# A change to a kernel

A Trainium2 kernel in raw Bass. Each change is traced through the code before it is run; then its result is given, and at the end why.

## The inputs

From the reference program:

~~~python
D_MODEL = 1024
BATCH = 1
SEQ = 256
DEPTH = 2
HEAD_DIM = 64
HGRN_WIDTH = D_MODEL // 4
HGRN_HEADS = HGRN_WIDTH // HEAD_DIM
HGRN_KEY_DIM = HEAD_DIM
HGRN_VAL_DIM = HEAD_DIM
HGRN_KEY_WIDTH = HGRN_HEADS * HGRN_KEY_DIM
HGRN_CHUNK = 64
ATTN_WIDTH = 3 * D_MODEL // 8
ATTN_HEADS = ATTN_WIDTH // HEAD_DIM
DILATED_PAIRS = ((128, 1), (512, 4), (2048, 16))
ATTN_BLOCK = 128
NUM_BUCKETS = 32
MAX_DISTANCE = 2048
SSM_WIDTH = D_MODEL - HGRN_WIDTH - ATTN_WIDTH
SSM_HEADS = SSM_WIDTH // HEAD_DIM
SSM_GROUPS = 2
SSM_STATE = 128
SSM_CONV = 4
SSM_CHUNK = 64
SSM_CONV_CH = SSM_WIDTH + 2 * SSM_GROUPS * SSM_STATE
MIX_WIDTH = HGRN_WIDTH + ATTN_WIDTH + SSM_WIDTH
IN_SIZES = (HGRN_KEY_WIDTH, HGRN_KEY_WIDTH, HGRN_WIDTH, HGRN_WIDTH, ATTN_WIDTH, ATTN_WIDTH, ATTN_WIDTH, SSM_WIDTH, SSM_CONV_CH, SSM_HEADS)
IN_COLS = 2 * HGRN_KEY_WIDTH + 2 * HGRN_WIDTH + 3 * ATTN_WIDTH + SSM_WIDTH + SSM_CONV_CH + SSM_HEADS
PEER_HEADS = 8
PEER_NKEYS = 128
PEER_DKEY = 128
def setup_inputs(seed=0):
    out = dict(first_inputs(seed))
    for name, value in second_inputs(seed + 1).items():
        if name != "x":
            out[name + "_2"] = value
    return out
def setup_inputs(seed=0):
    import zlib
    import numpy as np
    out = dict(_drawn_inputs(seed))
    spreads = {}
    factors = {'hgrn_norm_w': 6.446,
     'q_norm_w': 8.0,
     'k_norm_w': 8.0,
     'rel_bias': 3.554,
     'ssm_d': 5.503,
     'ssm_norm_w': 3.073,
     'ffn_norm_w': 8.0,
     'peer_w_query': 2.682,
     'peer_sub_keys': 2.692,
     'peer_down': 2.978,
     'peer_up': 2.681,
     'norm_mix_2': 4.598,
     'norm_ffn_2': 2.954,
     'norm_final_2': 8.21,
     'rg_conv_b_2': 3.059,
     'rg_b_a_2': 29.031,
     'rg_b_x_2': 22.028,
     'nsa_b_gate_2': 64.0,
     'nsa_pe_k_2': 64.0,
     'nsa_pe_v_2': 64.0}
    for name, (base, spread) in spreads.items():
        noise = np.random.default_rng([zlib.crc32(name.encode()), seed]).standard_normal(out[name].shape)
        drawn = base * np.exp(spread * noise) if base else spread * noise
        out[name] = jnp.asarray(drawn.astype(out[name].dtype))
    for name, factor in factors.items():
        out[name] = (out[name] * factor).astype(out[name].dtype)
    return out
~~~

## The kernel

This version passes the check below. Parts that the changes do not touch are left out, as marked.

~~~python
from contextlib import ExitStack
import numpy as np
import concourse.bass as bass
from concourse import mybir
F32 = mybir.dt.float32
U32 = mybir.dt.uint32
U8 = mybir.dt.uint8
ALU = mybir.AluOpType
ACT = mybir.ActivationFunctionType
AX = mybir.AxisListType
P = 128
T = 256
TT = T // P
D = 1024
KD = D // P
DEPTH = 2
HD = 64
SLOT = KD * 512
SLOTS = 3
EPS = 1e-6
U_I, U_G, U_Q, U_K, U_V, U_Z = 0, 256, 512, 896, 1280, 1664
AH = 6
SH = 6
SG = 2
PH = 8
TOPK = 16
NKEYS = 128
HYBRID_BLOCKS = 11
NSA_BLOCKS = 9
RG_BLOCKS_N = 7
STEPS_PEER = 128
STEPS_MLP = 32
RING = 4
NEG = -1.0e30
NUM_BUCKETS = 32
MAX_DISTANCE = 2048
NH = 16
NG = 4
NC = 15
ROWS = 64 * 3 + 384 + 6
COLS = 8 + 8 + 28 + 7
class Chain:
    def __init__(self, eng, sem):
        self.eng, self.sem, self.n = eng, sem, 0
    def add(self, ins):
        self.n += 1
        ins.then_inc(self.sem, 1)
    def sync(self):
        self.eng.wait_ge(self.sem, self.n)
    def link(self, ins):
        self.add(ins)
        self.sync()
def program(nc, I, out):
    ctx = ExitStack()
    with ctx:
        def sb(n, s, d=F32):
            return ctx.enter_context(nc.sbuf_tensor(n, s, d))
        ring = sb("weight_ring", [P, SLOTS * SLOT])
        X = sb("residual", [P, TT, D])
        HT = sb("hidden_T", [P, KD, T])
        arena = sb("arena", [P, 32768])
        ident = sb("identity", [P, P])
# ... lines 63 to 65 left out
        iota = sb("iota_row", [P, P])
        pcol = sb("column_params", [P, COLS])
        prow = sb("row_params", [P, ROWS])
        pdt = sb("dt_params", [SH, 4])
        lball = sb("lower_bounds", [P, DEPTH, 2])
        lb = sb("lower_bound_now", [P, 2, 2])
        subk = sb("sub_keys_T", [P, NKEYS])
        stat = sb("statistics", [P, 256])
        zrow = sb("zeros", [P, 512])
        bank = [ctx.enter_context(nc.psum_tensor(f"bank{i}", [P, 512], F32)) for i in range(8)]
        class Places:
            def __init__(self, at=0):
                self.at = at
            def __call__(self, *dims):
# ... lines 80 to 88 left out
        at = Places()
        QC, FC = at(512), at(512)
        U = at(TT, 2048)
        XC = at(7, T)
        DT = at(T)
        MIX = at(TT, D)
        MIXERS_AT = at.at
        GE, LC, BC, KEY = at(512), at(512), at(512), at(512)
        reset = at(512)
        EX = at(8, 512)
        QL, KL = at(2, 512), at(2, 512)
        AD = at(TT, 4, P)
        AX01 = at(4, P)
        OH, OS, GS = at(TT, 4, HD), at(TT, 4, HD), at(TT, 4, HD)
        at2 = Places(MIXERS_AT)
        TOEP = at2(AH, T)
        QK, SQ = at2(TT, 12, HD), at2(TT, 12, HD)
        QKT = at2(6, T)
        PR = at2(AH, 384)
        PT = at2(AH, 3, P)
        at3 = Places(MIXERS_AT)
        XV, XA = at3(7, T), at3(7, T)
        XS, XD = at3(TT, SH, HD), at3(TT, SH, HD)
        DEC = at3(SH, 384)
        SC = at3(SH, 384)
        GT = at3(SG, 384)
        ones, dtv, cum, tmp1, tmp2, tmp3, tmp4 = (at3(T) for _ in range(7))
        sel = at3(SH, P)
        YS, YQ, ZS = at3(TT, 384), at3(TT, 384), at3(TT, 384)
        at4 = Places()
        XN = at4(TT, D)
        JUNK = at4(TT, D)
        QT = at4(PH, T)
        S1 = at4(TT, 16, NKEYS)
        S2 = at4(TT, 16, NKEYS)
        V16, I16, I16F = at4(TT, 16, 16), at4(TT, 16, 16), at4(TT, 16, 16)
        CAND, CAND2 = at4(TT, PH, 256), at4(TT, PH, 256)
        TS, POS, PA, PB = at4(TT, PH, 16), at4(TT, PH, 16), at4(TT, PH, 16), at4(TT, PH, 16)
        N1, N2 = at4(TT, PH, 16), at4(TT, PH, 16)
        PAF, PBF = at4(TT, PH, 16), at4(TT, PH, 16)
        EQ = at4(TT, PH, 16, 16)
        at5 = Places(2 * TT * D)
        YG, XB, XR, RG_R, RG_I, RG_T, RG_V, RG_A = (at5(KD, T) for _ in range(8))
        rcol = at5(80)
# ... lines 133 to 135 left out
        ZC = at6(4, T)
        KS = at6(2, NG, T)
        VS = at6(2, TT, 256)
        GATE = at6(TT, 48)
        GV = at6(NH, 6)
        SB = at6(2, 800)
        PTN = at6(2, 1024)
        OA = at6(TT, D)
# ... lines 144 to 147 left out
        HID = at6(2, 2, 30)
        CBIAS = at6(4)
        KC = at6(60)
        VC = at6(4, HD)
        ncol = at6(16)
        nrow = at6(48 + D)
        WT = arena[:, :].rearrange("p (n t) -> p n t", t=T)
        scratch = ring[:, 2 * SLOT:3 * SLOT]
        IT = scratch[:, 0:768].rearrange("p (w t) -> p w t", t=T)
        OH1 = scratch[:, 768:768 + 1024].rearrange("p (s n) -> p s n", n=P)
        OH2 = scratch[:, 1792:1792 + 1024].rearrange("p (s n) -> p s n", n=P)
        act_g = scratch[:, 768:1280].rearrange("p (s n) -> p s n", n=T)
        act_c = scratch[:, 1280:2304].rearrange("p (s n) -> p s n", n=T)
        SST = stat[:, 0:24]
        names = (
            "block_loaded0 block_loaded1 block_loaded2 params_loaded sel_loaded gate_bank_free "
            "norm_squares norm_mean norm_root norm_scaled norm_turned norm_hidden "
            "proj_done proj_out_act proj_out_dve "
            "gate_exp forget_ready log_forget level_exponent level_decay level_qk level_scores level_kept "
# ... lines 167 to 170 left out
            "xs_turned xs_ready cum_rows decay_exponent decay_ready decayed_scores ssm_product z_silu ssm_mean ssm_root "
            "mix_turned mix_T out_added "
            "key_scores scores_copied gate_bent gate_exp_ready choice_ready choice_turned choice_T "
            "onehots_ready gates_product zeros_ready "
            "step_loaded0 step_loaded1 step_loaded2 step_loaded3 step_used hidden_ready hidden_act hidden_gated "
            "stream_added stage_done act_chain dve_chain pe_chain "
            "rg_gates rg_gate_act rg_half rg_tanh rg_root_in rg_root rg_state "
# ... lines 178 to 180 left out
        S = {n: ctx.enter_context(nc.semaphore(n)) for n in names}
        const_loaded = ctx.enter_context(nc.semaphore("const_loaded"))
        bias_product = ctx.enter_context(nc.semaphore("bias_product"))
        masks_ready = ctx.enter_context(nc.semaphore("masks_ready"))
        bounds_exp = ctx.enter_context(nc.semaphore("bounds_exp"))
        bounds_done = ctx.enter_context(nc.semaphore("bounds_done"))
        bias_ready = ctx.enter_context(nc.semaphore("bias_ready"))
        bias_stored = ctx.enter_context(nc.semaphore("bias_stored"))
        section_done = ctx.enter_context(nc.semaphore("section_done"))
        section_open = ctx.enter_context(nc.semaphore("section_open"))
        section_passed = ctx.enter_context(nc.semaphore("section_passed"))
        out_stored = ctx.enter_context(nc.semaphore("out_stored"))
        toep_dram = nc.dram_tensor("distance_bias_scratch", (AH, 384), F32, kind="Internal").ap()
        block = ctx.enter_context(nc.Block())
        def section_end(eng, n):
            eng.drain().then_inc(section_done, 1)
            eng.wait_ge(section_open, n + 1)
            eng.sem_inc(section_passed, 1)
        class Stages:
            def __init__(self, eng):
                self.eng, self.n = eng, 0
            def end(self):
                self.n += 1
                self.eng.drain().then_inc(S["stage_done"], 1)
                self.eng.wait_ge(S["stage_done"], 3 * self.n)
                self.eng.drain()
        @block.sync
        def _(sp):
            def dense(blocks, load):
                for b in range(blocks):
                    if b >= SLOTS:
                        sp.wait_ge(S["proj_done"], 2 * (b - SLOTS + 1))
                    s = b % SLOTS
                    sp.dma_start(ring[:, s * SLOT:(s + 1) * SLOT], load(b)).then_inc(S[f"block_loaded{s}"], 16)
            def stream(blocks, steps, load):
                sp.wait_ge(S["proj_done"], 2 * blocks)
                for r in range(RING):
                    sp.dma_start(ring[:, r * 2048:(r + 1) * 2048], load(r)).then_inc(S[f"step_loaded{r}"], 16)
                with sp.Fori(1, steps // RING) as it:
                    for r in range(RING):
                        sp.wait_ge(S["step_used"], it * RING + (r - RING + 1))
                        sp.dma_start(ring[:, r * 2048:(r + 1) * 2048], load(it * RING + r)).then_inc(
                            S[f"step_loaded{r}"], 16)
            def section_clear(n):
                sp.wait_ge(section_done, n * 3 + 3)
                sp.sem_inc(section_passed, 1)
                for name in names:
                    sp.sem_clear(S[name])
                sp.drain().then_inc(section_open, 1)
            for dst, name in ((ident, "c_ident"), (arena[:, 30300:31324].rearrange("p (l t) -> p l t", t=P), "c_masks"), (causal, "c_causal"), (anti, "c_anti"),
                              (iota, "c_iota"), (lball, "lower_bounds_in")):
                sp.dma_start(dst[:], I[name]).then_inc(const_loaded, 16)
            sp.dma_start(X[:], I["x"].rearrange("b (t p) d -> p (b t) d", p=P)).then_inc(const_loaded, 16)
            sp.dma_start(arena[0:NUM_BUCKETS + 1, 31600:31600 + AH], I["rel_bias_aug"]).then_inc(const_loaded, 16)
            sp.dma_start(arena[0:NUM_BUCKETS + 1, 31700:31700 + 384], I["c_bucket"]).then_inc(const_loaded, 16)
            sp.wait_ge(bias_ready, 1)
            sp.dma_start(toep_dram, arena[0:AH, 32200:32200 + 384]).then_inc(bias_stored, 16)
            sp.wait_ge(bias_stored, 16)
            with sp.Fori(0, DEPTH) as l:
                dense(HYBRID_BLOCKS, lambda b: I["dense_h"][l, b])
                stream(HYBRID_BLOCKS, STEPS_PEER, lambda i: I["experts"][l, i])
                section_clear(l)
            dense(RG_BLOCKS_N, lambda b: I["dense_rg"][b])
            stream(RG_BLOCKS_N, STEPS_MLP, lambda i: I["mlp"][0, i])
            section_clear(DEPTH)
            dense(NSA_BLOCKS, lambda b: I["dense_nsa"][b])
            stream(NSA_BLOCKS, STEPS_MLP, lambda i: I["mlp"][1, i])
            sp.wait_ge(S["final_out"], TT)
            sp.dma_start(out["y"].rearrange("b (t p) d -> p (b t) d", p=P), XN).then_inc(out_stored, 16)
            sp.wait_ge(out_stored, 16)
        @block.tensor
        def _(pe):
            mm = nc.tensor.matmul
            stages = Stages(pe)
            def turn(o, i, n=P):
                return nc.tensor.transpose(o, i, ident[0:n, 0:n])
            def norm(count):
                for tt in range(TT):
                    pe.wait_ge(S["norm_scaled"], count * TT + tt + 1)
                    for kq in range(2):
                        for k in range(4):
                            last = turn(bank[tt * 2 + kq][:, k * P:(k + 1) * P],
                                        XN[:, tt, (kq * 4 + k) * P:(kq * 4 + k + 1) * P])
                        last.then_inc(S["norm_turned"], 1)
# ... lines 265 to 329 left out
            def hybrid():
# ... lines 331 to 439 left out
                                      start=True, stop=True)
                            if h % 4 == 3:
                                last.then_inc(S["key_scores"], 1)
                pe.wait_ge(S["choice_ready"], 3)
                for w, src in enumerate((N1, N2, TS)):
                    for tt in range(TT):
                        last = turn(bank[w][:, tt * P:(tt + 1) * P], src[:, tt, :, :].rearrange("p a b -> p (a b)"))
                    last.then_inc(S["choice_turned"], 1)
                stages.end()
                with pe.Fori(0, T // 8) as it:
                    for half in range(2):
                        pe.wait_ge(S["onehots_ready"], it * 2 + (half + 1))
                        for j in range(4):
                            last = mm(bank[half][:, j * P:(j + 1) * P], OH1[:, half * 4 + j, :], OH2[:, half * 4 + j, :],
                                      start=True, stop=True)
                        last.then_inc(S["gates_product"], 1)
                stages.end()
                stream(STEPS_PEER)
            with pe.Fori(0, DEPTH) as l:
                hybrid()
                section_end(pe, l)
            stages.n = 0
# ... lines 462 to 478 left out
            pe.sem_inc(S["proj_done"], 2)
# ... lines 480 to 525 left out
            pe.sem_inc(S["proj_done"], 2)
# ... lines 527 to 586 left out
            norm(1)
            pe.wait_ge(S["norm_hidden"], 8)
            stream(STEPS_MLP)
        @block.scalar
        def _(act):
            A = nc.scalar.activation
            stages = Stages(act)
            chain = Chain(act, S["act_chain"])
            def norm(count):
                for tt in range(TT):
                    A(JUNK[:, tt, :], X[:, tt, :], ACT.Square, accum_out=SST[:, tt:tt + 1]).then_inc(S["norm_squares"], 1)
                act.wait_ge(S["norm_mean"], count + 1)
                A(SST[:, 4:6], SST[:, 2:4], ACT.Sqrt).then_inc(S["norm_root"], 1)
# ... lines 600 to 610 left out
            def hybrid(l):
# ... lines 612 to 666 left out
                for n in range(8):
                    act.wait_ge(S["key_scores"], n + 1)
                    h0, c = n // 2 % 2 * 4, n % 2
                    A(S1[:, n // 4, :, :].rearrange("p (h c) n -> p h c n", c=2)[:, h0:h0 + 4, c, :],
                      bank[n][:].rearrange("p (h n) -> p h n", h=4), ACT.Copy).then_inc(S["scores_copied"], 1)
                act.wait_ge(S["gate_bent"], 1)
                A(CAND[:, :, :, 0:16], TS[:], ACT.Exp).then_inc(S["gate_exp_ready"], 1)
                for w in range(3):
                    act.wait_ge(S["choice_turned"], w + 1)
                    A(IT[:, w, :], bank[w][:, 0:T], ACT.Copy).then_inc(S["choice_T"], 1)
                stages.end()
                act.sem_inc(S["gate_bank_free"], 2)
                with act.Fori(0, T // 8) as it:
                    for half in range(2):
                        act.wait_ge(S["gates_product"], it * 2 + (half + 1))
                        A(WT[:, :, bass.ds(it * 8 + half * 4, 4)], bank[half][:].rearrange("p (t n) -> p n t", t=4),
                          ACT.Copy).then_inc(S["gate_bank_free"], 1)
                stages.end()
                stream_act(STEPS_PEER, ACT.Gelu_apprx_tanh)
            def stream_act(steps, func):
                with act.Fori(0, steps // RING) as it:
                    for r in range(RING):
                        act.wait_ge(S["hidden_ready"], it * RING + (r + 1))
                        A(act_g[:, r % 2, :], bank[r % 2][:, 0:T], func).then_inc(S["hidden_act"], 1)
            with act.Fori(0, DEPTH) as l:
                hybrid(l)
                section_end(act, l)
            stages.n = 0
            act.dma_start(rcol, I["cols_rg"]).then_inc(S["params_loaded"], 16)
            norm(0)
            for b in range(2):
# ... lines 698 to 775 left out
        def _(dve):
            V = nc.vector
# ... lines 778 to 780 left out
            def bc(ap, shape):
                return ap.broadcast_to(shape)
            def norm(count, weights):
                dve.wait_ge(S["norm_squares"], 2 * count + 2)
                V.tensor_scalar(SST[:, 2:4], SST[:, 0:2], 1.0 / D, EPS, ALU.mult, ALU.add).then_inc(S["norm_mean"], 1)
                dve.wait_ge(S["norm_root"], count + 1)
                link(V.reciprocal(SST[:, 6:8], SST[:, 4:6]))
                for tt in range(TT):
                    V.tensor_scalar(XN[:, tt, :], X[:, tt, :], SST[:, 6 + tt:7 + tt], None, ALU.mult).then_inc(
                        S["norm_scaled"], 1)
                turned_out(S["norm_turned"], S["norm_hidden"], 4 * count, weights)
# ... lines 792 to 824 left out
            dve.wait_ge(bounds_done, 3)
            V.reciprocal(lo, lo).then_inc(bounds_done, 1)
            dve.wait_ge(bounds_done, 4)
            V.tensor_tensor(lball[:, 1, :], lball[:, 1, :], lo, ALU.mult).then_inc(bounds_done, 1)
            V.memset(lball[:, 0, :], 0.0).then_inc(bounds_done, 1)
            dve.wait_ge(bounds_done, 6)
            dve.wait_ge(masks_ready, 1)
            dve.wait_ge(bias_product, 1)
            V.tensor_copy(arena[0:AH, 32200:32200 + 384], bank[0][0:AH, 0:384]).then_inc(bias_ready, 1)
            dve.wait_ge(bias_ready, 1)
            def hybrid(l):
                V.memset(zrow[:], 0.0).then_inc(S["zeros_ready"], 1)
                dve.wait_ge(S["params_loaded"], 64)
                link(V.tensor_copy(lb[:, 0, :], lball[:, bass.ds(l, 1), :].rearrange("p a b -> p (a b)")))
                link(V.tensor_scalar(lb[:, 1, :], lb[:, 0, :], -1.0, 1.0, ALU.mult, ALU.add))
                norm(0, pcol[:, 0:8])
                out_half(0, FC)
# ... lines 842 to 1038 left out
                    add(V.max(V16[:, a, b, 0:8], S1[:, a, b, :]))
                sync()
                for a, b in rowsn:
                    add(V.match_replace(S2[:, a, b, :], V16[:, a, b, 0:8], S1[:, a, b, :], -3.0e38))
                    add(V.max_index(i16[:, a, b, 0:8], V16[:, a, b, 0:8], S1[:, a, b, :]))
                sync()
                for a, b in rowsn:
                    add(V.max(V16[:, a, b, 8:16], S2[:, a, b, :]))
                sync()
                for a, b in rowsn:
                    add(V.max_index(i16[:, a, b, 8:16], V16[:, a, b, 8:16], S2[:, a, b, :]))
                sync()
                add(V.tensor_copy(I16F[:], i16))
                for tt in range(TT):
# ... lines 1053 to 1060 left out
                    add(V.max(TS[:, a, b, 0:8], CAND[:, a, b, :]))
                sync()
                for a, b in rowsc:
                    add(V.match_replace(CAND2[:, a, b, :], TS[:, a, b, 0:8], CAND[:, a, b, :], -3.0e38))
                    add(V.max_index(pos[:, a, b, 0:8], TS[:, a, b, 0:8], CAND[:, a, b, :]))
                sync()
                for a, b in rowsc:
                    add(V.max(TS[:, a, b, 8:16], CAND2[:, a, b, :]))
                sync()
                for a, b in rowsc:
                    add(V.max_index(pos[:, a, b, 8:16], TS[:, a, b, 8:16], CAND2[:, a, b, :]))
                sync()
                N1f, N2f = N1[:].rearrange("p a b c -> p (a b) c"), N2[:].rearrange("p a b c -> p (a b) c")
                tsf = TS[:].rearrange("p a b c -> p (a b) c")
# ... lines 1075 to 1089 left out
                    V.tensor_reduce(n, eq, AX.X, ALU.add).then_inc(S["choice_ready"], 1)
# ... lines 1091 to 1094 left out
                link(V.reciprocal(stat[:, 32:48], SST[:, 0:16]))
                V.tensor_tensor(TS[:], ge, bc(stat[:, 32:48].rearrange("p (a b) -> p a b", a=2).unsqueeze(3), [P, 2, PH, 16]),
                                ALU.mult).then_inc(S["choice_ready"], 1)
                stages.end()
                with dve.Fori(0, T // 8) as it:
                    for half in range(2):
                        dve.wait_ge(S["gate_bank_free"], it * 2 + (half + 1))
                        for j in range(4):
                            t = it * 8 + (half * 4 + j)
                            V.tensor_scalar(OH1[:, half * 4 + j, :], iota[:], IT[:, 0, bass.ds(t, 1)], None, ALU.is_equal)
                            last = V.tensor_scalar(OH2[:, half * 4 + j, :], iota[:], IT[:, 1, bass.ds(t, 1)], IT[:, 2, bass.ds(t, 1)],
                                                   ALU.is_equal, ALU.mult)
                        last.then_inc(S["onehots_ready"], 1)
                stages.end()
                stream_dve(STEPS_PEER, True)
            def add_rows(first):
                n = 0
                for b in (first, first + 1):
                    for tt in range(TT):
                        dve.wait_ge(S["proj_done"], 2 * b + 1 + tt)
                        c0 = (b - first) * 512
                        n += 1
                        V.tensor_tensor(X[:, tt, c0:c0 + 512], X[:, tt, c0:c0 + 512], bank[4 + 2 * (b % 2) + tt][:],
                                        ALU.add).then_inc(S["out_added"], 1)
                    dve.wait_ge(S["out_added"], n)
                    dve.sem_inc(S["proj_out_dve"], 1)
# ... lines 1121 to 1129 left out
                    tt, c0 = o // 2, (o % 2) * 512
                    V.tensor_tensor(X[:, tt, c0:c0 + 512], X[:, tt, c0:c0 + 512], bank[4 + o][:], ALU.add).then_inc(
                        S["stream_added"], 1)
            with dve.Fori(0, DEPTH) as l:
                hybrid(l)
                section_end(dve, l)
            stages.n = 0
# ... lines 1137 to 1277 left out
def constants():
# ... lines 1279 to 1281 left out
    c["c_iota"] = np.tile(np.arange(P, dtype=np.float32), (P, 1))
# ... lines 1283 to 1308 left out
def blocks_of(w, n=512):
    rows, cols = w.shape
    pad = -cols % n
    if pad:
        w = np.concatenate([w, np.zeros((rows, pad), w.dtype)], 1)
    v = w.reshape(KD, P, (cols + pad) // n, n).transpose(2, 1, 0, 3)
    return v.reshape(-1, P, KD * n)
def by_column(v):
    return v.reshape(-1, P).T
def layouts(a):
# ... lines 1319 to 1323 left out
                             for l in range(DEPTH)])
    m["cols_h"] = np.stack([np.concatenate([
        by_column(a["attn_norm_w"][l]), by_column(a["ffn_norm_w"][l]),
        a["ssm_conv_w"][l].reshape(4, 7, P).transpose(2, 1, 0).reshape(P, 28), by_column(a["ssm_conv_b"][l])], 1) for l in range(DEPTH)])
    m["rows_h"] = np.concatenate([a["hgrn_norm_w"], a["q_norm_w"], a["k_norm_w"], a["ssm_norm_w"], a["ssm_d"]], 1)
    m["dts_h"] = np.stack([a["ssm_dt_bias"], a["ssm_a_log"]], 2)
    m["subk_h"] = a["peer_sub_keys"].transpose(0, 1, 3, 2).reshape(DEPTH, P, NKEYS)
    down = a["peer_down"].reshape(DEPTH, NKEYS, NKEYS, KD, P).transpose(0, 2, 4, 3, 1).reshape(DEPTH, NKEYS, P, D)
    up = a["peer_up"].reshape(DEPTH, NKEYS, NKEYS, D).transpose(0, 2, 1, 3)
    m["experts"] = np.concatenate([down, up], 3)
    gates = np.concatenate([a["rg_w_a_2"][0], a["rg_w_x_2"][0]], 2).reshape(D, 512)
    m["dense_rg"] = np.concatenate([blocks_of(a["rg_w_in_2"][0]), blocks_of(gates), blocks_of(a["rg_w_out_2"][0])])
    m["cols_rg"] = np.concatenate([
# ... lines 1337 to 1347 left out
    up = a["mlp_w_up_2"].reshape(2, KD, P, f, P).transpose(0, 3, 2, 1, 4).reshape(2, f, P, D)
    m["mlp"] = np.concatenate([up, a["mlp_w_down_2"].reshape(2, f, P, D)], 3)
    return {k: np.ascontiguousarray(v) for k, v in m.items()}
def kernel(**inputs):
# ... lines 1352 to 1355 left out
    ins = {n: nc.dram_tensor("in_" + n, a.shape, mybir.dt.from_np(a.dtype), kind="ExternalInput").ap() for n, a in arrays.items()}
    y = nc.dram_tensor("y_out", (1, T, D), F32, kind="ExternalOutput").ap()
# ... lines 1358 to 1361 left out
~~~

## The check

Each version is built for the chip and then run in the instruction-level simulator with its race detector on. The run must end, and the outputs must be finite and agree with the reference within bounds. A version can fail by a data race, a semaphore race, a deadlock, NaN or inf, wrong values, a read of memory that it has not written, or a refusal by the build. The simulator fills memory that was never written with NaN and refuses most reads of bytes that still belong to an earlier tile. The race detector takes semaphore waits and drains, with what follows from them, as order. Queue order serves between TensorE's matmuls and transposes, except in the row-tile case below; on another engine it does not order a compute instruction's write after an earlier compute instruction's read, whatever the distance. It also counts as data races, when nothing orders them, two engines on one PSUM bank and 32-partition quadrant, reads included; two matmuls from different row tiles of one tiling mode into one bank and quadrant; and two Pool instructions in which different Q7 cores both read or both write the same 16 partitions, the cores being counted from each operand's start partition. A wait on an engine's compute instruction covers its earlier compute instructions. Most reads of SBUF or PSUM bytes last written under another tensor's name are refused, padding included.

## Change 1, to the kernel above

~~~diff
--- before.py
+++ after.py
@@ -28,7 +28,6 @@
 HYBRID_BLOCKS = 11
 NSA_BLOCKS = 9
 RG_BLOCKS_N = 7
-STEPS_PEER = 128
 STEPS_MLP = 32
 RING = 4
 NEG = -1.0e30
@@ -38,7 +37,14 @@
 NG = 4
 NC = 15
 ROWS = 64 * 3 + 384 + 6
-COLS = 8 + 8 + 28 + 7
+COLS = 8 + 8 + 28 + 7 + 1
+DT_TOK = 192
+GT_TOK = T - DT_TOK
+HALF = NKEYS // 2
+GROUPS = DT_TOK // 8
+TILES = GT_TOK * PH * TOPK // P
+GBUF = 3
+PAIRS = NKEYS
 class Chain:
     def __init__(self, eng, sem):
         self.eng, self.sem, self.n = eng, sem, 0
@@ -72,6 +78,11 @@
         subk = sb("sub_keys_T", [P, NKEYS])
         stat = sb("statistics", [P, 256])
         zrow = sb("zeros", [P, 512])
+        fold = sb("fold_halves", [P, GT_TOK])
+        pack = sb("choice_pack", [P, 2, P])
+        picked = sb("choice_by_pair", [P, 2, TILES])
+        adot = sb("pair_dots", [P, 8])
+        cpair = sb("pair_weights", [P, 8])
         bank = [ctx.enter_context(nc.psum_tensor(f"bank{i}", [P, 512], F32)) for i in range(8)]
         class Places:
             def __init__(self, at=0):
@@ -118,15 +129,22 @@
         at4 = Places()
         XN = at4(TT, D)
         JUNK = at4(TT, D)
-        QT = at4(PH, T)
-        S1 = at4(TT, 16, NKEYS)
-        S2 = at4(TT, 16, NKEYS)
+        HACT = arena[:, 0:NKEYS * DT_TOK].rearrange("p (n t) -> p n t", t=DT_TOK)
+        OT = arena[:, 0:KD * DT_TOK].rearrange("p (k t) -> p k t", t=DT_TOK)
+        at4 = Places(HALF * DT_TOK)
+        CAND = at4(TT, PH, 256)
         V16, I16, I16F = at4(TT, 16, 16), at4(TT, 16, 16), at4(TT, 16, 16)
-        CAND, CAND2 = at4(TT, PH, 256), at4(TT, PH, 256)
         TS, POS, PA, PB = at4(TT, PH, 16), at4(TT, PH, 16), at4(TT, PH, 16), at4(TT, PH, 16)
         N1, N2 = at4(TT, PH, 16), at4(TT, PH, 16)
         PAF, PBF = at4(TT, PH, 16), at4(TT, PH, 16)
-        EQ = at4(TT, PH, 16, 16)
+        assert at4.at <= NKEYS * DT_TOK
+        at4 = Places(NKEYS * DT_TOK)
+        PAIR = at4(GBUF, 2 * D)
+        ACC, GX = at4(D), at4(D)
+        at4 = Places(NKEYS * DT_TOK)
+        S1 = at4(TT, 16, NKEYS)
+        QT = at4(PH, T)
+        EQ = Places(NKEYS * DT_TOK)(TT, PH, 16, 16)
         at5 = Places(2 * TT * D)
         YG, XB, XR, RG_R, RG_I, RG_T, RG_V, RG_A = (at5(KD, T) for _ in range(8))
         rcol = at5(80)
@@ -151,16 +169,15 @@
         VC = at6(4, HD)
         ncol = at6(16)
         nrow = at6(48 + D)
-        WT = arena[:, :].rearrange("p (n t) -> p n t", t=T)
         scratch = ring[:, 2 * SLOT:3 * SLOT]
-        IT = scratch[:, 0:768].rearrange("p (w t) -> p w t", t=T)
-        OH1 = scratch[:, 768:768 + 1024].rearrange("p (s n) -> p s n", n=P)
-        OH2 = scratch[:, 1792:1792 + 1024].rearrange("p (s n) -> p s n", n=P)
+        IT = scratch[:, 0:3 * DT_TOK].rearrange("p (w t) -> p w t", t=DT_TOK)
+        OH1 = scratch[:, 576:576 + 2048].rearrange("p (s t n) -> p s t n", s=2, n=P)
+        OH2 = scratch[:, 2624:2624 + 1024].rearrange("p (s t n) -> p s t n", s=2, n=HALF)
         act_g = scratch[:, 768:1280].rearrange("p (s n) -> p s n", n=T)
         act_c = scratch[:, 1280:2304].rearrange("p (s n) -> p s n", n=T)
         SST = stat[:, 0:24]
         names = (
-            "block_loaded0 block_loaded1 block_loaded2 params_loaded sel_loaded gate_bank_free "
+            "block_loaded0 block_loaded1 block_loaded2 params_loaded sel_loaded "
             "norm_squares norm_mean norm_root norm_scaled norm_turned norm_hidden "
             "proj_done proj_out_act proj_out_dve "
             "gate_exp forget_ready log_forget level_exponent level_decay level_qk level_scores level_kept "
@@ -171,7 +188,8 @@
             "xs_turned xs_ready cum_rows decay_exponent decay_ready decayed_scores ssm_product z_silu ssm_mean ssm_root "
             "mix_turned mix_T out_added "
             "key_scores scores_copied gate_bent gate_exp_ready choice_ready choice_turned choice_T "
-            "onehots_ready gates_product zeros_ready "
+            "onehots_ready gates_product zeros_ready hidden_kept gated routing_done pack_ready pack_moved "
+            "pair_loaded0 pair_loaded1 pair_loaded2 pair_dot pair_act pair_weight pair_added pair_rows down_done down_copied back_turned "
             "step_loaded0 step_loaded1 step_loaded2 step_loaded3 step_used hidden_ready hidden_act hidden_gated "
             "stream_added stage_done act_chain dve_chain pe_chain "
             "rg_gates rg_gate_act rg_half rg_tanh rg_root_in rg_root rg_state "
@@ -221,8 +239,18 @@
                         sp.wait_ge(S["step_used"], it * RING + (r - RING + 1))
                         sp.dma_start(ring[:, r * 2048:(r + 1) * 2048], load(it * RING + r)).then_inc(
                             S[f"step_loaded{r}"], 16)
+            def peer(blocks, load):
+                for i in range(PAIRS):
+                    r = i % RING
+                    if i < RING:
+                        sp.wait_ge(S["proj_done"], 2 * blocks - 2 + i // 2 * 2)
+                    elif i < PAIRS // 2 + RING:
+                        sp.wait_ge(S["hidden_ready"], 2 * (i - RING + 1))
+                    else:
+                        sp.wait_ge(S["step_used"], i - RING + 1 - PAIRS // 2)
+                    sp.dma_start(ring[:, r * 2048:(r + 1) * 2048], load(i)).then_inc(S[f"step_loaded{r}"], 16)
             def section_clear(n):
-                sp.wait_ge(section_done, n * 3 + 3)
+                sp.wait_ge(section_done, n * 4 + 4)
                 sp.sem_inc(section_passed, 1)
                 for name in names:
                     sp.sem_clear(S[name])
@@ -238,7 +266,7 @@
             sp.wait_ge(bias_stored, 16)
             with sp.Fori(0, DEPTH) as l:
                 dense(HYBRID_BLOCKS, lambda b: I["dense_h"][l, b])
-                stream(HYBRID_BLOCKS, STEPS_PEER, lambda i: I["experts"][l, i])
+                peer(HYBRID_BLOCKS, lambda i: I["experts"][l, i])
                 section_clear(l)
             dense(RG_BLOCKS_N, lambda b: I["dense_rg"][b])
             stream(RG_BLOCKS_N, STEPS_MLP, lambda i: I["mlp"][0, i])
@@ -440,21 +468,80 @@
                                       start=True, stop=True)
                             if h % 4 == 3:
                                 last.then_inc(S["key_scores"], 1)
+                pe.wait_ge(S["hidden_kept"], 2)
+                for k in range(KD):
+                    for rep in range(2):
+                        last = mm(bank[5 + k // 4][64 * rep:64 * rep + 64, (k % 4) * P:(k % 4 + 1) * P], HT[:, k, DT_TOK:T], ident[:],
+                                  start=True, stop=True)
+                last.then_inc(S["pair_rows"], 1)
+                peer()
+            def peer():
+                gate_bank = lambda n: bank[(2, 3, 4)[n % 3] if n < GROUPS else (2, 3, 0)[n % 3]]
+                def hidden(s):
+                    i = s // 2
+                    pe.wait_ge(S[f"step_loaded{i % RING}"], 16 * (i // RING + 1))
+                    pe.wait_ge(S["hidden_kept"], s + 1)
+                    w = ring[:, (i % RING) * 2048 + (s % 2) * 1024:(i % RING) * 2048 + (s % 2 + 1) * 1024]
+                    for k in range(KD):
+                        last = mm(bank[s % 2][:, 0:DT_TOK], w[:, k * P:(k + 1) * P], HT[:, k, 0:DT_TOK],
+                                  start=k == 0, stop=k == KD - 1)
+                    last.then_inc(S["hidden_ready"], 1)
+                def gates(n):
+                    pe.wait_ge(S["onehots_ready"], n + 1)
+                    if n >= 3:
+                        pe.wait_ge(S["gated"], n - 2)
+                    if n >= GROUPS:
+                        pe.wait_ge(S["hidden_kept"], NKEYS + 2)
+                    for j in range(8):
+                        last = mm(gate_bank(n)[:, j * HALF:(j + 1) * HALF], OH1[:, n % 2, j, :], OH2[:, n % 2, j, :],
+                                  start=True, stop=True)
+                    last.then_inc(S["gates_product"], 1)
+                def back(s):
+                    i = NKEYS // 2 + s // 2
+                    pe.wait_ge(S[f"step_loaded{i % RING}"], 16 * (i // RING + 1))
+                    w = ring[:, (i % RING) * 2048 + (s % 2) * 1024:(i % RING) * 2048 + (s % 2 + 1) * 1024]
+                    for k in range(KD):
+                        last = mm(bank[4 + k // 2][:, (k % 2) * DT_TOK:(k % 2 + 1) * DT_TOK], w[:, k * P:(k + 1) * P], HACT[:, s, :],
+                                  start=s == 0 and k % 2 == 0, stop=s == NKEYS - 1, skip_group_check=True)
+                    if s % 2:
+                        last.then_inc(S["step_used"], 1)
+                    return last
+                for s in range(48):
+                    hidden(s)
                 pe.wait_ge(S["choice_ready"], 3)
                 for w, src in enumerate((N1, N2, TS)):
-                    for tt in range(TT):
-                        last = turn(bank[w][:, tt * P:(tt + 1) * P], src[:, tt, :, :].rearrange("p a b -> p (a b)"))
-                    last.then_inc(S["choice_turned"], 1)
-                stages.end()
-                with pe.Fori(0, T // 8) as it:
-                    for half in range(2):
-                        pe.wait_ge(S["onehots_ready"], it * 2 + (half + 1))
-                        for j in range(4):
-                            last = mm(bank[half][:, j * P:(j + 1) * P], OH1[:, half * 4 + j, :], OH2[:, half * 4 + j, :],
-                                      start=True, stop=True)
-                        last.then_inc(S["gates_product"], 1)
-                stages.end()
-                stream(STEPS_PEER)
+                    turn(bank[2 + w][:, 0:P], src[:, 0, :, :].rearrange("p a b -> p (a b)"))
+                    turn(bank[2 + w][:, P:DT_TOK], src[0:DT_TOK - P, 1, :, :].rearrange("p a b -> p (a b)"),
+                         DT_TOK - P).then_inc(S["choice_turned"], 1)
+                for s in range(48, HALF):
+                    hidden(s)
+                n = 0
+                for s in range(HALF, NKEYS):
+                    hidden(s)
+                    while n < GROUPS and s >= HALF + 1 + int(2.45 * n):
+                        gates(n)
+                        n += 1
+                pe.wait_ge(S["gated"], GROUPS)
+                for s in range(HALF):
+                    back(s)
+                    while n < 2 * GROUPS and s >= 1 + int(2.45 * (n - GROUPS)):
+                        gates(n)
+                        n += 1
+                pe.wait_ge(S["gated"], 2 * GROUPS)
+                for s in range(HALF, NKEYS):
+                    last = back(s)
+                pe.wait_ge(S["step_used"], PAIRS // 2)
+                pe.sem_inc(S["down_done"], 1)
+                pe.wait_ge(S["down_copied"], 4)
+                for k in range(KD):
+                    last = turn(bank[k // 4][:, (k % 4) * P:(k % 4 + 1) * P], OT[:, k, 0:P])
+                last.then_inc(S["back_turned"], 1)
+                for k in range(KD):
+                    turn(bank[2 + k // 4][0:DT_TOK - P, (k % 4) * P:(k % 4 + 1) * P], OT[:, k, P:DT_TOK])
+                pe.wait_ge(S["pair_added"], TILES)
+                for q in range(2):
+                    last = mm(bank[2 + q][DT_TOK - P:P, :], fold[:], ACC[:, q * 512:(q + 1) * 512], start=True, stop=True)
+                last.then_inc(S["back_turned"], 1)
             with pe.Fori(0, DEPTH) as l:
                 hybrid()
                 section_end(pe, l)
@@ -587,6 +674,22 @@
             norm(1)
             pe.wait_ge(S["norm_hidden"], 8)
             stream(STEPS_MLP)
+        @block.gpsimd
+        def _(pool):
+            with pool.Fori(0, DEPTH) as l:
+                pool.wait_ge(S["pack_ready"], 1)
+                lo = DT_TOK - P
+                for h in range(2):
+                    pool.dma_start(picked[64 * h:64 * h + 64, :, :], pack[lo:P, :, h * TILES:(h + 1) * TILES]).then_inc(S["pack_moved"], 16)
+                pool.wait_ge(S["pack_moved"], 32)
+                for j in range(TILES):
+                    if j >= GBUF:
+                        pool.wait_ge(S["pair_added"], j - GBUF + 1)
+                    pool.indirect_dma_start(PAIR[:, j % GBUF, :], None, I["expert_rows"],
+                                            bass.IndirectOffsetOnAxis(ap=picked[:, 0, j:j + 1].bitcast(U32), axis=0)).then_inc(
+                                                S[f"pair_loaded{j % GBUF}"], 16)
+                section_end(pool, l)
+            section_end(pool, DEPTH)
         @block.scalar
         def _(act):
             A = nc.scalar.activation
@@ -669,20 +772,42 @@
                     h0, c = n // 2 % 2 * 4, n % 2
                     A(S1[:, n // 4, :, :].rearrange("p (h c) n -> p h c n", c=2)[:, h0:h0 + 4, c, :],
                       bank[n][:].rearrange("p (h n) -> p h n", h=4), ACT.Copy).then_inc(S["scores_copied"], 1)
+                act.wait_ge(S["scores_copied"], 8)
+                act.sem_inc(S["hidden_kept"], 2)
+                act.wait_ge(S["pair_rows"], 1)
+                for q in range(2):
+                    A(GX[:, q * 512:(q + 1) * 512], bank[5 + q][:], ACT.Copy).then_inc(S["pair_rows"], 1)
+                def hidden(s):
+                    act.wait_ge(S["hidden_ready"], s + 1)
+                    A(HACT[:, s, :], bank[s % 2][:, 0:DT_TOK], ACT.Gelu_apprx_tanh).then_inc(S["hidden_kept"], 1)
+                def pair(j):
+                    act.wait_ge(S["pair_dot"], j + 1)
+                    u = j % 6
+                    A(cpair[:, u:u + 1], adot[:, u:u + 1], ACT.Gelu_apprx_tanh).then_inc(S["pair_act"], 1)
+                    act.wait_ge(S["pair_act"], j + 1)
+                    A(cpair[:, u:u + 1], cpair[:, u:u + 1], ACT.Copy, scale=picked[:, 1, j:j + 1]).then_inc(S["pair_weight"], 1)
+                for s in range(48):
+                    hidden(s)
                 act.wait_ge(S["gate_bent"], 1)
                 A(CAND[:, :, :, 0:16], TS[:], ACT.Exp).then_inc(S["gate_exp_ready"], 1)
                 for w in range(3):
                     act.wait_ge(S["choice_turned"], w + 1)
-                    A(IT[:, w, :], bank[w][:, 0:T], ACT.Copy).then_inc(S["choice_T"], 1)
-                stages.end()
-                act.sem_inc(S["gate_bank_free"], 2)
-                with act.Fori(0, T // 8) as it:
-                    for half in range(2):
-                        act.wait_ge(S["gates_product"], it * 2 + (half + 1))
-                        A(WT[:, :, bass.ds(it * 8 + half * 4, 4)], bank[half][:].rearrange("p (t n) -> p n t", t=4),
-                          ACT.Copy).then_inc(S["gate_bank_free"], 1)
-                stages.end()
-                stream_act(STEPS_PEER, ACT.Gelu_apprx_tanh)
+                    A(IT[:, w, :], bank[2 + w][:, 0:DT_TOK], ACT.Copy).then_inc(S["choice_T"], 1)
+                for s in range(48, HALF):
+                    hidden(s)
+                act.wait_ge(S["routing_done"], 1)
+                j = 0
+                for s in range(HALF, NKEYS):
+                    hidden(s)
+                    while j < GROUPS and s >= HALF + 2 + int(2.45 * (j + 1)):
+                        pair(j)
+                        j += 1
+                for j in range(GROUPS, TILES):
+                    pair(j)
+                act.wait_ge(S["down_done"], 1)
+                for q in range(2):
+                    A(OT[:, 2 * q:2 * q + 2, :].rearrange("p a b -> p (a b)"), bank[4 + q][:, 0:2 * DT_TOK], ACT.Copy).then_inc(
+                        S["down_copied"], 1)
             def stream_act(steps, func):
                 with act.Fori(0, steps // RING) as it:
                     for r in range(RING):
@@ -827,7 +952,8 @@
             dve.wait_ge(bounds_done, 4)
             V.tensor_tensor(lball[:, 1, :], lball[:, 1, :], lo, ALU.mult).then_inc(bounds_done, 1)
             V.memset(lball[:, 0, :], 0.0).then_inc(bounds_done, 1)
-            dve.wait_ge(bounds_done, 6)
+            V.tensor_tensor(fold[:], ident[:, 0:GT_TOK], ident[:, GT_TOK:P], ALU.add).then_inc(bounds_done, 1)
+            dve.wait_ge(bounds_done, 7)
             dve.wait_ge(masks_ready, 1)
             dve.wait_ge(bias_product, 1)
             V.tensor_copy(arena[0:AH, 32200:32200 + 384], bank[0][0:AH, 0:384]).then_inc(bias_ready, 1)
@@ -1039,14 +1165,16 @@
                     add(V.max(V16[:, a, b, 0:8], S1[:, a, b, :]))
                 sync()
                 for a, b in rowsn:
-                    add(V.match_replace(S2[:, a, b, :], V16[:, a, b, 0:8], S1[:, a, b, :], -3.0e38))
                     add(V.max_index(i16[:, a, b, 0:8], V16[:, a, b, 0:8], S1[:, a, b, :]))
                 sync()
                 for a, b in rowsn:
-                    add(V.max(V16[:, a, b, 8:16], S2[:, a, b, :]))
+                    add(V.match_replace(S1[:, a, b, :], V16[:, a, b, 0:8], S1[:, a, b, :], -3.0e38))
                 sync()
                 for a, b in rowsn:
-                    add(V.max_index(i16[:, a, b, 8:16], V16[:, a, b, 8:16], S2[:, a, b, :]))
+                    add(V.max(V16[:, a, b, 8:16], S1[:, a, b, :]))
+                sync()
+                for a, b in rowsn:
+                    add(V.max_index(i16[:, a, b, 8:16], V16[:, a, b, 8:16], S1[:, a, b, :]))
                 sync()
                 add(V.tensor_copy(I16F[:], i16))
                 for tt in range(TT):
@@ -1061,14 +1189,16 @@
                     add(V.max(TS[:, a, b, 0:8], CAND[:, a, b, :]))
                 sync()
                 for a, b in rowsc:
-                    add(V.match_replace(CAND2[:, a, b, :], TS[:, a, b, 0:8], CAND[:, a, b, :], -3.0e38))
                     add(V.max_index(pos[:, a, b, 0:8], TS[:, a, b, 0:8], CAND[:, a, b, :]))
                 sync()
                 for a, b in rowsc:
-                    add(V.max(TS[:, a, b, 8:16], CAND2[:, a, b, :]))
+                    add(V.match_replace(CAND[:, a, b, :], TS[:, a, b, 0:8], CAND[:, a, b, :], -3.0e38))
                 sync()
                 for a, b in rowsc:
-                    add(V.max_index(pos[:, a, b, 8:16], TS[:, a, b, 8:16], CAND2[:, a, b, :]))
+                    add(V.max(TS[:, a, b, 8:16], CAND[:, a, b, :]))
+                sync()
+                for a, b in rowsc:
+                    add(V.max_index(pos[:, a, b, 8:16], TS[:, a, b, 8:16], CAND[:, a, b, :]))
                 sync()
                 N1f, N2f = N1[:].rearrange("p a b c -> p (a b) c"), N2[:].rearrange("p a b c -> p (a b) c")
                 tsf = TS[:].rearrange("p a b c -> p (a b) c")
@@ -1095,18 +1225,68 @@
                 link(V.reciprocal(stat[:, 32:48], SST[:, 0:16]))
                 V.tensor_tensor(TS[:], ge, bc(stat[:, 32:48].rearrange("p (a b) -> p a b", a=2).unsqueeze(3), [P, 2, PH, 16]),
                                 ALU.mult).then_inc(S["choice_ready"], 1)
-                stages.end()
-                with dve.Fori(0, T // 8) as it:
-                    for half in range(2):
-                        dve.wait_ge(S["gate_bank_free"], it * 2 + (half + 1))
-                        for j in range(4):
-                            t = it * 8 + (half * 4 + j)
-                            V.tensor_scalar(OH1[:, half * 4 + j, :], iota[:], IT[:, 0, bass.ds(t, 1)], None, ALU.is_equal)
-                            last = V.tensor_scalar(OH2[:, half * 4 + j, :], iota[:], IT[:, 1, bass.ds(t, 1)], IT[:, 2, bass.ds(t, 1)],
-                                                   ALU.is_equal, ALU.mult)
-                        last.then_inc(S["onehots_ready"], 1)
-                stages.end()
-                stream_dve(STEPS_PEER, True)
+                dve.wait_ge(S["choice_ready"], 3)
+                lo = DT_TOK - P
+                pk = slice(lo, P)
+                link(V.scalar_tensor_tensor(pack[pk, 1, :], N1[pk, 1, :, :].rearrange("p a b -> p (a b)"), float(NKEYS),
+                                            N2[pk, 1, :, :].rearrange("p a b -> p (a b)"), ALU.mult, ALU.add))
+                link(V.tensor_scalar(pack[pk, 0, :].bitcast(U32), pack[pk, 1, :], pcol[pk, COLS - 1:COLS], None, ALU.add))
+                link(V.tensor_copy(pack[pk, 1, :], TS[pk, 1, :, :].rearrange("p a b -> p (a b)")))
+                dve.sem_inc(S["pack_ready"], 1)
+                dve.wait_ge(S["choice_T"], 3)
+                dve.sem_inc(S["routing_done"], 1)
+                gate_bank = lambda n: bank[(2, 3, 4)[n % 3] if n < GROUPS else (2, 3, 0)[n % 3]]
+                def onehots(n):
+                    g, half = n % GROUPS, n // GROUPS
+                    if n >= 2:
+                        dve.wait_ge(S["gates_product"], n - 1)
+                    it = IT[:, :, 8 * g:8 * g + 8].unsqueeze(3)
+                    V.tensor_tensor(OH1[:, n % 2, :, :], bc(iota[:].unsqueeze(1), [P, 8, P]), bc(it[:, 0], [P, 8, P]), ALU.is_equal)
+                    e = OH2[:, n % 2, :, :]
+                    link(V.tensor_tensor(e, bc(iota[:, half * HALF:(half + 1) * HALF].unsqueeze(1), [P, 8, HALF]),
+                                         bc(it[:, 1], [P, 8, HALF]), ALU.is_equal))
+                    V.tensor_tensor(e, e, bc(it[:, 2], [P, 8, HALF]), ALU.mult).then_inc(S["onehots_ready"], 1)
+                def keep(n):
+                    g, half = n % GROUPS, n // GROUPS
+                    dve.wait_ge(S["gates_product"], n + 1)
+                    dve.wait_ge(S["hidden_kept"], 2 + HALF * (half + 1))
+                    h = HACT[:, half * HALF:(half + 1) * HALF, 8 * g:8 * g + 8]
+                    V.tensor_tensor(h, h, gate_bank(n)[:].rearrange("p (t n) -> p n t", t=8), ALU.mult).then_inc(S["gated"], 1)
+                def dot(j):
+                    dve.wait_ge(S[f"pair_loaded{j % GBUF}"], 16 * (j // GBUF + 1))
+                    rows = PAIR[:, j % GBUF, 0:D]
+                    V.tensor_tensor_reduce(out=rows, in0=rows, in1=GX, scale=1.0, scalar=0.0, op0=ALU.mult, op1=ALU.add,
+                                           accum_out=adot[:, j % 6:j % 6 + 1]).then_inc(S["pair_dot"], 1)
+                def weigh(j):
+                    dve.wait_ge(S["pair_weight"], j + 1)
+                    rows, c = PAIR[:, j % GBUF, D:2 * D], cpair[:, j % 6:j % 6 + 1]
+                    if j == 0:
+                        V.tensor_scalar(ACC, rows, c, None, ALU.mult).then_inc(S["pair_added"], 1)
+                    else:
+                        dve.wait_ge(S["pair_added"], j)
+                        V.scalar_tensor_tensor(ACC, rows, c, ACC, ALU.mult, ALU.add).then_inc(S["pair_added"], 1)
+                dve.wait_ge(S["pair_rows"], 3)
+                for n in range(2 * GROUPS):
+                    onehots(n)
+                    if n:
+                        keep(n - 1)
+                    dot(n)
+                    if n:
+                        weigh(n - 1)
+                keep(2 * GROUPS - 1)
+                for j in range(2 * GROUPS, TILES):
+                    dot(j)
+                    weigh(j - 1)
+                weigh(TILES - 1)
+                dve.wait_ge(S["down_done"], 1)
+                for q in range(2, 4):
+                    V.tensor_copy(OT[:, 2 * q:2 * q + 2, :].rearrange("p a b -> p (a b)"), bank[4 + q][:, 0:2 * DT_TOK]).then_inc(
+                        S["down_copied"], 1)
+                for tt in range(TT):
+                    dve.wait_ge(S["back_turned"], tt + 1)
+                    for q in range(2):
+                        V.tensor_tensor(X[:, tt, q * 512:(q + 1) * 512], X[:, tt, q * 512:(q + 1) * 512], bank[2 * tt + q][:],
+                                        ALU.add).then_inc(S["stream_added"], 1)
             def add_rows(first):
                 n = 0
                 for b in (first, first + 1):
@@ -1324,13 +1504,16 @@
                              for l in range(DEPTH)])
     m["cols_h"] = np.stack([np.concatenate([
         by_column(a["attn_norm_w"][l]), by_column(a["ffn_norm_w"][l]),
-        a["ssm_conv_w"][l].reshape(4, 7, P).transpose(2, 1, 0).reshape(P, 28), by_column(a["ssm_conv_b"][l])], 1) for l in range(DEPTH)])
+        a["ssm_conv_w"][l].reshape(4, 7, P).transpose(2, 1, 0).reshape(P, 28), by_column(a["ssm_conv_b"][l]),
+        np.full((P, 1), l * NKEYS * NKEYS, np.float32)], 1) for l in range(DEPTH)])
     m["rows_h"] = np.concatenate([a["hgrn_norm_w"], a["q_norm_w"], a["k_norm_w"], a["ssm_norm_w"], a["ssm_d"]], 1)
     m["dts_h"] = np.stack([a["ssm_dt_bias"], a["ssm_a_log"]], 2)
     m["subk_h"] = a["peer_sub_keys"].transpose(0, 1, 3, 2).reshape(DEPTH, P, NKEYS)
     down = a["peer_down"].reshape(DEPTH, NKEYS, NKEYS, KD, P).transpose(0, 2, 4, 3, 1).reshape(DEPTH, NKEYS, P, D)
     up = a["peer_up"].reshape(DEPTH, NKEYS, NKEYS, D).transpose(0, 2, 1, 3)
-    m["experts"] = np.concatenate([down, up], 3)
+    pairs = lambda v: v.reshape(DEPTH, NKEYS // 2, 2, P, D).transpose(0, 1, 3, 2, 4).reshape(DEPTH, NKEYS // 2, P, 2 * D)
+    m["experts"] = np.concatenate([pairs(down), pairs(up)], 1)
+    m["expert_rows"] = np.concatenate([a["peer_down"].reshape(-1, D), a["peer_up"].reshape(-1, D)], 1)
     gates = np.concatenate([a["rg_w_a_2"][0], a["rg_w_x_2"][0]], 2).reshape(D, 512)
     m["dense_rg"] = np.concatenate([blocks_of(a["rg_w_in_2"][0]), blocks_of(gates), blocks_of(a["rg_w_out_2"][0])])
     m["cols_rg"] = np.concatenate([
~~~

### Trace

1. Hunks in diff order.
- Constants: `DT_TOK`=192, `GT_TOK`=64, `HALF`=64, `GROUPS`=24, `TILES`=64, `GBUF`=3, `PAIRS`=128; `COLS` 51→52.
- New SBUF `fold`, `pack`, `picked`, `adot`, `cpair`.
- Arena remapped: `HACT`, `OT`, `CAND`.., `PAIR`, `ACC`, `GX`, `S1`, `QT`, `EQ`; `S2`, `CAND2`, `WT` gone; `IT`, `OH1` resized, `OH2` moved and reshaped.
- Semaphores: one removed, sixteen added.
- SP: `peer`; `section_clear` counts 4 engines.
- PE: `hidden`, `gates`, `back`, transposes back, fold product.
- Pool: new block with gathers.
- ACT: hidden, pair, copies.
- DVE: in-place top-k, pack, onehots, keep, dot, weigh.
- Host: `cols_h`, paired `experts`, `expert_rows`.

2. Space. New tensors per partition: 256+1024+512+32+32 = 1856 bytes. Printed old ones: 49152+8192+8192+131072+512+512+208+2328+48+512+1024+2048 = 203800 (`pcol` already at 52). With the new ones 205656, against about 212,800 usable. Three allocation lines are left out, so the total cannot be formed; about 7,100 bytes remain for them. The semaphore total is also partly left out.

3. Arena layout. `HACT` 0..24576. `CAND` 12288..16384, the V16 family to 17920, four buffers to 18944, N1/N2 to 19456, PAF/PBF to 19968; the assert holds. `PAIR` 24576..30720, `ACC` to 31744, `GX` to 32768, exactly the end. `S1` 24576..28672, `QT` to 30720, `EQ` on `S1`. Scratch: IT to 576, OH1 to 2624, OH2 to 3648, inside 4096.

4. Does hidden overwrite routing data? ACT steps 0..63 reach 12288 only, below `CAND`. Step 64 is behind `act.wait_ge(S["routing_done"], 1)`. DVE posts that after `choice_ready` 3, linked pack writes and `choice_T` 3, and the last of these follows PE's transposes of N1, N2, TS. XN under steps 0..10 was read by PE before `hidden_ready`. Closed.

5. Does a gather land on live S1, QT or EQ? Pool starts after `pack_ready`, which follows the wait on `choice_ready` 3 covering DVE's earlier EQ and S1 accesses. PE's QT reads precede `key_scores`, then `scores_copied`, on which the S1 contents depend. GX is written at 31744, outside all three.

6. SP loads. i=0,1 occupy slot 0, whose last block is 9: the wait is 20 = 2*10. i=2,3 use slot 1, block 10: 22. i=4 waits `hidden_ready` 2 (steps 0,1 read slot 0); i=67 waits 128, step 127. i=68 waits `step_used` 1, i=127 waits 60 = pair 123, same slot. PE's threshold is `16 * (i // RING + 1)`, last 512. One load is in flight per slot semaphore. Block 8's slot is scratch, and IT is written only after PE's later transposes.

7. PSUM in hidden and gates. `hidden_kept` starts at 2 after all eight score copies; hidden(s) waits s+1, meaning s-2 is copied from bank s%2. Gates banks are 2,3,4 for n<24; n=3 waits `gated` 1. n=24 takes bank 2, last used by n=21, and waits 22. n=26 takes bank 0 after `hidden_kept` 130. Choice transposes into 2,3,4 are copied before `choice_T` 3 and hence before onehots. Pair rows go to banks 5,6 at partitions 0 and 64, all with K=128, so they are different column tiles of one row tile.

8. Accumulation in `back`. It begins after `gated` 24, freeing bank 4; GX reads of 5,6 are ordered through `pair_rows` 3, DVE and `gated`. At s=0 the even k has start and the odd k does not. The Trainium skill's PSUM page states that the first matmul clears written bits for the whole bank over its quadrants, so columns 192..383 are overwritten at s=0 and then accumulated. Later even k has no start. Correct sums, no cleared neighbour.

9. Can the interleave deadlock? PE gates(n) sits after hidden 65+int(2.45n). It needs onehots(n), behind weigh(n-2), needing ACT pair(n-2) after hidden 66+int(2.45(n-1)). n=2: PE has done 69, ACT needs 68. n=23: PE has done 121, ACT needs 119. pair(j) needs dot(j), behind keep(j-1) and gates(j-1); j=23 sits after 124 while gates(22) is after 118. dot(n) needs gather n, needing `pair_added` n-2, given by weigh(n-3) two trips earlier. Second half: ACT has no more hidden work, keep(24) needs gates(24) at s=1, and gates(47) is at s=57. No cycle. Before that, PE's 48 hidden steps match ACT's 48 before `gate_exp_ready`.

10. One-hot reuse. Trip n waits `gates_product` n-1, so gates(n-2) has released slot n%2; PE had itself waited on DVE's in-place multiply. The equality result is linked before it is multiplied. `(t n)` matches j*64 columns, and OH2 uses the half's iota. `keep` waits 66 or 130 before touching its half of HACT.

11. Pair path. `pack` partitions 64..127 are tokens 192..255, choices split 64/64 into partitions 0..63 and 64..127; GX holds the tokens twice. The index is N1*128+N2+l*16384, at most 32767, exact in fp32 and converted to U32; `expert_rows` has 32768 rows. Both pack DMAs share one semaphore but the wait is for the full 32. All picked bytes are written before the gathers, and ACT's read follows through `pair_loaded` and `pair_dot`.

12. Small buffers. Is `cpair` column j%6 rewritten too soon? ACT waits for dot(j), which comes after weigh(j-2), so weigh(j-6) is finished. adot is read by pair(j-6) before weigh(j-6). ACT waits `pair_act` before its in-place Copy. ACC is guarded by `pair_added` j. Slot refill waits for weigh(j-3), after dot(j-3).

13. In-place top-k: max, sync, max_index, sync, match_replace, sync, max, sync. Each write after a read has a sync; indices are taken before replacement. EQ over S1 comes after the last index sync.

14. Tail. `step_used` 64 proves all back products are done, then `down_done`. ACT copies banks 4,5 and DVE 6,7 to OT over consumed HACT. PE waits 4, writes banks 0,1 (readers done by 130 and `gated` 48) and 2,3. The fold product writes partitions 64..127 of banks 2,3 after `pair_added` 64, summing p and p+64 into token 192+p. X adds wait `back_turned` 1 and 2. Tokens 128..191 occupy partitions 0..63.

15. Operands. The K=64 choice transposes use row tile 0 beside K=128 ones, not two row tiles of one mode. DVE input pairs start in the same quadrant (64 or 0). Pool touches SBUF and DRAM only. ACT's per-partition scale is a legal pointer operand. `fold` reads `ident`; DVE's wait on `const_loaded` is in left-out lines, and `bounds_done` 7 counts the added increment.

16. Sections. Pool ends each with `section_done`; 4, 8, 12 match n*4+4, including `section_end(pool, DEPTH)`; the other engines' third end is left out. All new names are cleared after every engine has stopped. Three engines each lose two `stages.end()`, so counts stay equal; the orders they gave are replaced as in steps 4 to 7.

17. Host. `pairs` puts step 2i in columns 0..1023 and 2i+1 after, matching `(s % 2) * 1024`; down steps by N2, and N1 comes onto the partitions of the product, as with the one-hots.

18. Weighing. No fault follows from printed lines. The riskiest access is HACT step 64 over routing buffers, closed by the `routing_done` wait; next is the PE/ACT/DVE interleave, closed by step 9. Remaining doubt lies in unseen allocations and builder details. The forecast is a pass.

Verdict before the run: it passes the check (chance of passing: 84 in 100).

### Result

The version failed with a semaphore race.

~~~text
SemaphoreRace: Pool (I-6797) drains, which waits for semaphore $175 pack_moved to reach 64, the software DGE's count for the DMAs it queued on it, but the semaphore is at 32 after being decremented or cleared without a dma_reset: on hardware Pool is still waiting (dma_reset the semaphore before clearing it).
~~~

## Trying a fix

The message says that Pool's drain expects `pack_moved` at 64, the software DGE's running count, but finds 32. Each layer's two pack DMAs add 32, and `section_clear` clears every entry of `names` between the layers. The clear leaves the DGE's count standing, so layer 1 gives 64 against 32. Change 1 set this off by putting `pack_moved` in `names`. `pair_loaded0` to `pair_loaded2` have the same fault: their gathers add 352, 336 and 336 per layer. A repair must leave all four uncleared and make the waits cumulative. Pool, unrolled over `DEPTH`, can hold those totals as constants and report each landed gather on the cleared `pack_ready`. That spares DVE 64 loop-dependent thresholds and adds no semaphore or reset call.

~~~diff
--- before.py
+++ after.py
@@ -189,6 +189,6 @@
             "mix_turned mix_T out_added "
             "key_scores scores_copied gate_bent gate_exp_ready choice_ready choice_turned choice_T "
-            "onehots_ready gates_product zeros_ready hidden_kept gated routing_done pack_ready pack_moved "
-            "pair_loaded0 pair_loaded1 pair_loaded2 pair_dot pair_act pair_weight pair_added pair_rows down_done down_copied back_turned "
+            "onehots_ready gates_product zeros_ready hidden_kept gated routing_done pack_ready "
+            "pair_dot pair_act pair_weight pair_added pair_rows down_done down_copied back_turned "
             "step_loaded0 step_loaded1 step_loaded2 step_loaded3 step_used hidden_ready hidden_act hidden_gated "
             "stream_added stage_done act_chain dve_chain pe_chain "
@@ -198,4 +198,5 @@
         ).split()
         S = {n: ctx.enter_context(nc.semaphore(n)) for n in names}
+        S.update({n: ctx.enter_context(nc.semaphore(n)) for n in ("pack_moved", "pair_loaded0", "pair_loaded1", "pair_loaded2")})
         const_loaded = ctx.enter_context(nc.semaphore("const_loaded"))
         bias_product = ctx.enter_context(nc.semaphore("bias_product"))
@@ -677,10 +678,14 @@
         @block.gpsimd
         def _(pool):
-            with pool.Fori(0, DEPTH) as l:
+            def landed(l, j):
+                per_layer = len(range(j % GBUF, TILES, GBUF))
+                pool.wait_ge(S[f"pair_loaded{j % GBUF}"], 16 * (l * per_layer + j // GBUF + 1))
+                pool.sem_inc(S["pack_ready"], 1)
+            for l in range(DEPTH):
                 pool.wait_ge(S["pack_ready"], 1)
                 lo = DT_TOK - P
                 for h in range(2):
                     pool.dma_start(picked[64 * h:64 * h + 64, :, :], pack[lo:P, :, h * TILES:(h + 1) * TILES]).then_inc(S["pack_moved"], 16)
-                pool.wait_ge(S["pack_moved"], 32)
+                pool.wait_ge(S["pack_moved"], 32 * (l + 1))
                 for j in range(TILES):
                     if j >= GBUF:
@@ -689,4 +694,7 @@
                                             bass.IndirectOffsetOnAxis(ap=picked[:, 0, j:j + 1].bitcast(U32), axis=0)).then_inc(
                                                 S[f"pair_loaded{j % GBUF}"], 16)
+                    if j:
+                        landed(l, j - 1)
+                landed(l, TILES - 1)
                 section_end(pool, l)
             section_end(pool, DEPTH)
@@ -1254,5 +1262,5 @@
                     V.tensor_tensor(h, h, gate_bank(n)[:].rearrange("p (t n) -> p n t", t=8), ALU.mult).then_inc(S["gated"], 1)
                 def dot(j):
-                    dve.wait_ge(S[f"pair_loaded{j % GBUF}"], 16 * (j // GBUF + 1))
+                    dve.wait_ge(S["pack_ready"], j + 2)
                     rows = PAIR[:, j % GBUF, 0:D]
                     V.tensor_tensor_reduce(out=rows, in0=rows, in1=GX, scale=1.0, scalar=0.0, op0=ALU.mult, op1=ALU.add,
~~~

The DGE counts and the four uncleared semaphores now agree: 64, 704, 672 and 672 after two layers. Pool waits for DVE's first `pack_ready` increment before adding its own, so gather j lands at count j+2. Gather j waits for weigh(j-3), behind dot(j-2), whose report Pool posted one turn earlier; no cycle forms. SBUF and the semaphore total are unchanged. The risk left is a later fault that this stop hid, in the remaining sections or the values. Chance of passing: 80 in 100.

The patched version passed the check.

The pass confirms that four uncleared semaphores and cumulative waits cure the fault; the patched version was not run on a chip. It is not the only repair, as the try's "must" has it: the message names a `dma_reset` before the clear, which was not tried. The message named `pack_moved` alone; that the three `pair_loaded` semaphores would fail alike follows from the same rule and was not run apart. With these left uncleared, DVE's old thresholds would already be met in layer 1 by layer 0's gathers, so its wait had to change; the relay through `pack_ready` is one way. With the relay the third gather of each layer, which nothing held back before, waits for the first to land. Pool's loop is also written out per layer.

## Why change 1 failed

The rule comes from the message: this Pool drain waits for the software DGE's count for the DMAs that it queued on `pack_moved`, and a plain clear does not rewind it. The earlier kernel cleared `names` too, but its printed DMAs are issued from SP and ACT. By the message Pool would still be waiting on hardware, so a chip would likely hang (not run).

The trace in hindsight. Step 16 went wrong. It closed the sections with "All new names are cleared after every engine has stopped" and so asked only whether the clear was ordered against the engines. It assumed that a semaphore fed by Pool's DMAs may be cleared like one fed by compute instructions.

The printed code held the parts: the names in `names`, `.then_inc(S["pack_moved"], 16)` on `pool.dma_start`, the loop over `DEPTH`, the clear between its trips, and `eng.drain()` in `section_end`. What the trace lacked was Pool's queued count carried through a second trip.

Step 11 tested the wait for 32 within one section, where it holds. Step 18 is false where it says that no fault follows from printed lines, and it left the doubt to unseen allocations and builder details.

To carry over. When DMAs issued from Pool count again on a semaphore after it is cleared or decremented without a `dma_reset`, in a loop or not, compare at each later Pool drain behind them the total queued on that semaphore with the value that it can then reach. A wait that is right between two clears does not show that the drain can end.
